# A change to a kernel

A Trainium2 kernel in raw Bass. Each change is traced through the code before it is run; then its result is given, and at the end why.

## The inputs

From the reference program:

~~~python
D_MODEL = 2048
BATCH = 1
SEQ = 512
DEPTH = 1
DEC_BATCH = 8
DEC_SEQ = 1
PAST_LEN = 256
PAGE_SIZE = 128
HEAD_DIM = 64
N_HEADS = 16
D_ATTN = N_HEADS * HEAD_DIM
D_CONV = D_MODEL - D_ATTN
CONV_W = 3
DIL_STEPS = 128
DILATIONS = (1, 4, 16)
WINDOWS = tuple(DIL_STEPS * d for d in DILATIONS)
W_MAX = max(WINDOWS)
N_BUCKETS = 32
MAX_EXACT = N_BUCKETS // 2
MAX_DIST = W_MAX
D_FF = ((8 * D_MODEL + 2) // 3 + 255) // 256 * 256
D_PLE = 256
EPS = 1e-6
SPLITS = [D_ATTN, 2 * D_ATTN, 3 * D_ATTN, 3 * D_ATTN + D_CONV, 3 * D_ATTN + 2 * D_CONV]
D_IN = 3 * D_ATTN + 3 * D_CONV
kernel_name = "hymba_dilated_swa_shortconv_step"
_drawn_inputs = setup_inputs
def setup_inputs(seed: int = 0) -> dict:
    key = jax.random.key(seed)
    ks = jax.random.split(key, 24)
    f32 = jnp.float32
    nrm = lambda k, shape, s=1.0: jax.random.normal(k, shape, f32) * s
    gain = lambda k, shape: 1.0 + 0.05 * jax.random.normal(k, shape, f32)
    L_buf = min(W_MAX, PAST_LEN)
    return {
        "x_prompt": nrm(ks[0], (BATCH, SEQ, D_MODEL)),
        "x_sample": nrm(ks[1], (DEC_BATCH, DEC_SEQ, D_MODEL)),
        "p_prompt": nrm(ks[2], (DEPTH, BATCH, SEQ, D_PLE)),
        "p_sample": nrm(ks[3], (DEPTH, DEC_BATCH, DEC_SEQ, D_PLE)),
        "cache_k": nrm(ks[4], (DEPTH, DEC_BATCH, L_buf, N_HEADS, HEAD_DIM)),
        "cache_v": nrm(ks[5], (DEPTH, DEC_BATCH, L_buf, N_HEADS, HEAD_DIM)),
        "state_conv": nrm(ks[6], (DEPTH, DEC_BATCH, CONV_W - 1, D_CONV)),
        "rel_bias": nrm(ks[7], (N_BUCKETS, N_HEADS), 0.5),
        "g_mix": gain(ks[8], (DEPTH, D_MODEL)),
        "w_in": nrm(ks[9], (DEPTH, D_MODEL, D_IN), D_MODEL ** -0.5),
        "q_norm": gain(ks[10], (DEPTH, HEAD_DIM)),
        "k_norm": gain(ks[11], (DEPTH, HEAD_DIM)),
        "conv_w": nrm(ks[12], (DEPTH, CONV_W, D_CONV), CONV_W ** -0.5),
        "g_attn_out": gain(ks[13], (DEPTH, D_ATTN)),
        "g_conv_out": gain(ks[14], (DEPTH, D_CONV)),
        "w_out": nrm(ks[15], (DEPTH, D_ATTN + D_CONV, D_MODEL), (D_ATTN + D_CONV) ** -0.5),
        "g_ffn": gain(ks[16], (DEPTH, D_MODEL)),
        "w_gate": nrm(ks[17], (DEPTH, D_MODEL, D_FF), D_MODEL ** -0.5),
        "w_up": nrm(ks[18], (DEPTH, D_MODEL, D_FF), D_MODEL ** -0.5),
        "w_down": nrm(ks[19], (DEPTH, D_FF, D_MODEL), D_FF ** -0.5),
        "g_ple": gain(ks[20], (DEPTH, D_MODEL)),
        "w_ple_gate": nrm(ks[21], (DEPTH, D_MODEL, D_MODEL), D_MODEL ** -0.5),
        "w_ple_proj": nrm(ks[22], (DEPTH, D_PLE, D_MODEL), D_PLE ** -0.5),
    }
def setup_inputs(seed=0):
    import zlib
    import numpy as np
    out = dict(_drawn_inputs(seed))
    spreads = {}
    factors = {'g_ple': 21.502}
    for name, (base, spread) in spreads.items():
        noise = np.random.default_rng([zlib.crc32(name.encode()), seed]).standard_normal(out[name].shape)
        drawn = base * np.exp(spread * noise) if base else spread * noise
        out[name] = __import__('jax').numpy.asarray(drawn.astype(out[name].dtype))
    for name, factor in factors.items():
        out[name] = (out[name] * factor).astype(out[name].dtype)
    return out
~~~

## The kernel

This version passes the check below. Parts that the changes do not touch are left out, as marked.

~~~python
from contextlib import ExitStack
import numpy as np
import concourse.bass as bass
from concourse import mybir
F32 = mybir.dt.float32
F32R = mybir.dt.float32r
ALU = mybir.AluOpType
ACT = mybir.ActivationFunctionType
X = mybir.AxisListType.X
P = 128
D_MODEL, SEQ, DEC, PAST = 2048, 512, 8, 256
HEADS, HD = 16, 64
# ... lines 13 to 19 left out
T = SEQ + DEC
HALF = T // 2
KT = D_MODEL // P
KA = D_ATTN // P
KC = D_CONV // P
QB = SEQ // P
# ... lines 26 to 40 left out
KINDS = (V_, K_, Q_, H_, C_, B_)
PAIR_UNITS = 2 * len(KINDS)
U_CONV = KA * PAIR_UNITS
# ... lines 44 to 52 left out
T_CONV = KA * len(KINDS)
T_ATTN = T_CONV + KT
# ... lines 55 to 61 left out
SQ_X = 0
SQ_CONV = SQ_X + 2 * (KC + KA - 1)
SQ_ATTN = SQ_X + 2 * (KC + KA)
SQ_FFN = SQ_ATTN
SQ_PLE = SQ_FFN + 2 * KT
N_X, N_CONV, N_ATTN, N_FFN, N_PLE = range(1, 6)
CONSTANTS = 13
# ... lines 69 to 75 stand in the diff
def bucket_table():
    dist = SEQ - 1 - np.arange(BIAS_W)
    n = np.maximum(dist, 1)
    large = MAX_EXACT + (np.log(n.astype(np.float32) / MAX_EXACT)
# ... lines 80 to 99 left out
def build(nc, cache_k, cache_v, state_conv, rel_bias, w_in, w_out, w_down, w_ple_gate, w_gate, w_up,
# ... lines 101 to 103 left out
    skew_dram = nc.dram_tensor("skew_dram", (HEADS, P, SEQ), F32, kind="Internal").ap()
    row_dram = nc.dram_tensor("row_dram", (KA, DEC, 2, ROW_W), F32, kind="Internal").ap()
    h_dram = nc.dram_tensor("h_dram", (P, KT, T), F32, kind="Internal").ap()
    f_dram = nc.dram_tensor("f_dram", (P, FT, 2, T), F32, kind="Internal").ap()
    ctx = ExitStack()
    def sem(name):
        return ctx.enter_context(nc.semaphore(name))
# ... lines 111 to 118 left out
    rstd = sb("rstd", [P, T])
    gsq = sb("gsq", [P, T])
    tmp = sb("tmp", [P, 4, T])
# ... lines 122 to 131 left out
    hid = sb("hid", [P, KT, T], scope=lower)
# ... lines 133 to 139 left out
    v_t = sb("v_t", [P, T], scope=mix)
    k_t = sb("k_t", [P, T], scope=mix)
    q_t = sb("q_t", [P, T], scope=mix)
# ... lines 143 to 194 left out
    after = ExitStack()
# ... lines 196 to 200 left out
    def halves(tile):
        return tile.rearrange("p (h t) -> p h t", h=2)
# ... lines 203 to 234 left out
    aux = ctx.enter_context(nc.psum_tensor("aux", [P, 4, 512], F32))
    BANK_S, BANK_D, BANK_T, BANK_O = range(4)
# ... lines 237 to 240 left out
    def first_to(u):
        return aux[:, BANK_T, 0:HALF] if u == 2 else bank(BANK_OF[u])
    def acc_of(slot):
        return acc[:, slot, :, 0:HALF]
    spare = aux[:, BANK_T:BANK_O + 1, 0:HALF]
    aux_sum = (aux.rearrange("p b f -> p (b f)")[:, 0:2 * (1024 - HALF)]
# ... lines 247 to 251 left out
    s_read = sem("product_read")
    s_x = sem("operand_tile_split")
    s_xhi = sem("operand_hi_written")
    l_table, l_state = sem("table_landed"), sem("state_landed")
# ... lines 256 to 262 stand in the diff
    s_qk, s_cols = sem("qk_normed"), sem("sample_cols")
    s_qkhi, s_khi2, s_qk2 = sem("qk_hi"), sem("k_hi_doubled"), sem("qk_split")
    s_nat, s_vhi, s_v2 = sem("v_transposed"), sem("v_hi"), sem("v_split")
    s_u, s_tap, s_conv = sem("u_ready"), sem("conv_tap"), sem("conv_ready")
    s_ident, s_sqs, s_zero, s_pad = (sem("identity_cleared"), sem("squares_step"), sem("squares_cleared"),
# ... lines 268 to 281 left out
    s_xspread = sem("first_rstd_transposed")
    s_xwide = sem("first_rstd_spread")
    s_wv = sem("cached_values_times_prob")
    s_nsum, s_nroot, s_ninv = sem("norm_summed"), sem("norm_root"), sem("norm_rstd")
    l_res = [sem(f"residual_landed{i}") for i in range(2)]
    s_h = sem("h_tile_summed")
# ... lines 288 to 310 left out
    def _(sp):
# ... lines 312 to 317 left out
        def load_x(g):
            sp.dma_start(hid[:, g * XP:(g + 1) * XP, :], x_tiles[:, g * XP:(g + 1) * XP, :]).then_inc(l_x[g], 16)
        def pair(at, j, first=False):
# ... lines 321 to 332 stand in the diff
        for part, m0 in enumerate((KT // 2, 0)):
            with sp.Fori(0, 2) as i:
                at = Span(U_CONV + part * KT // 2, 4, i)
# ... lines 336 to 414 left out
    def _(pe):
# ... lines 416 to 448 left out
        def attention(a, g, final=False):
# ... lines 450 to 474 left out
            if g <= 7:
# ... lines 476 to 482 left out
                out, q = aux[:, BANK_S, 0:(qb + 1) * P], q_both[e][:, qb * P:(qb + 1) * P]
# ... lines 484 to 486 left out
            if g in (1, 2):
# ... lines 488 to 491 left out
                for b in range(4):
                    n = 4 * (g - 1) + b
                    done = nc.tensor.transpose(aux[:, BANK_D, b * P:(b + 1) * P],
                                               qkv_s[:, 0, n:n + 1].broadcast_to([P, P]), ident[:, :])
                done.then_inc(s_qb, 1)
            if g == 5:
                pe.wait_ge(s_key, 4 * a + 4)
                for t in range(KCACHE):
                    nc.tensor.transpose(aux[0:2 * DEC, BANK_D, t * P:(t + 1) * P], key_sc[:, t, :], ident[:, :])
                mm(aux[0:2 * DEC, BANK_D, PAST:PAST + 1], kq_pair[:, :, :], ones[:, 0:1],
                   start=True, stop=True).then_inc(s_str, 1)
            if g == 7:
                pe.wait_ge(s_row, 5 * a + 5)
                mm(aux[:, BANK_D, KCACHE * 2 * DEC:(KCACHE + 1) * 2 * DEC], ones[0:2 * DEC, :], new_diag[:, :],
                   start=True, stop=True)
                for t in range(KCACHE):
                    done = nc.tensor.transpose(aux[:, BANK_D, t * 2 * DEC:(t + 1) * 2 * DEC],
                                               row[:, t * P:(t + 1) * P], ident[0:2 * DEC, 0:2 * DEC])
                done.then_inc(s_str, 1)
            if g == 9:
                if not final:
                    pe.wait_ge(s_root, 2 * a + 3)
                pe.wait_ge(s_wv, 3 * a + 3)
                for b in range(DEC):
                    done = mm(aux[:, BANK_D, b:b + 1], kv[:, KCACHE * b, :], ones[:, 0:1], start=True, stop=True)
                done.then_inc(s_spv, 1)
        def heads(j, a, g):
            if g == 8:
                if a is not None:
                    pe.wait_ge(s_biased, 8 * a + 8)
                    pe.wait_ge(s_pc, a + 1)
                else:
                    pe.wait_ge(s_xwide, 1)
# ... lines 525 to 527 left out
                pe.wait_ge(s_root, 2 * j + 1)
                pe.wait_ge(s_sq, 2 * j + 2)
                spread_sum(headsum, sq).then_inc(s_ssq, 1)
            if g == 10:
# ... lines 532 to 538 stand in the diff
                done.then_inc(s_nat, 1)
            if g == 11 and a is not None:
                pe.wait_ge(s_out, 4 * a + 2)
        def pair(at, j, a):
            for g in range(PAIR_UNITS):
                n = g // 2
                if g % 2 == 0 and (a is not None or n >= 2):
# ... lines 546 to 556 stand in the diff
                                            ident[:, :])
                    nc.tensor.transpose(aux[:, BANK_D, 0:DEC], gsq[0:DEC, QB:QB + 1].broadcast_to([DEC, P]),
                                        ident[0:DEC, 0:DEC]).then_inc(s_xspread, 1)
                if a is not None:
                    attention(a, g)
# ... lines 562 to 564 left out
        for h in range(2):
            done = mm(aux[0:HEADS, BANK_S + h, 0:BIAS_W // 2], rel[:, :],
# ... lines 567 to 569 left out
        with pe.Fori(0, KA - 1) as a:
            pair(Span(PAIR_UNITS, PAIR_UNITS, a), a + 1, a)
        at = Span(U_CONV)
        for i in range(2):
            pe.wait_ge(s_read, T_CONV + i - 1)
            unit(at, i, mixed, range(KC - 1), i, True, False, (s_x, KT + 1) if i == 0 else None, signal=False)
        unit(at, 0, mixed, (KC - 1,), 0, False, True, (s_x, KT + KC), n0=KC - 1)
        pe.wait_ge(s_sqs, SQ_CONV)
# ... lines 578 to 581 left out
        pe.wait_ge(s_ninv, N_CONV)
        pe.wait_ge(s_biased, 8 * (KA - 1))
        for b in range(QB):
            nc.tensor.transpose(aux[:, BANK_S, b * P:(b + 1) * P], gsq[:, b:b + 1].broadcast_to([P, P]), ident[:, :])
        nc.tensor.transpose(aux[:, BANK_D, 0:DEC], gsq[0:DEC, QB:QB + 1].broadcast_to([DEC, P]),
                            ident[0:DEC, 0:DEC]).then_inc(s_wide, 1)
        for i in range(2, KT):
            if i == 2:
                pe.wait_ge(s_v2, KA)
                pe.wait_ge(s_o, 2 * (KA - 1))
                unit(at, i, mixed, range(KC), None, True, True, to=spare)
                pe.wait_ge(s_wide, 2)
# ... lines 594 to 604 stand in the diff
            at = Span(U_ATTN, 4, i)
            for b in range(4):
                pe.wait_ge(s_read, i * 4 + (T_ATTN + b - 1))
                unit(at, b, mixed, range(KC, KT), b % 2, True, True, (s_x, KT + KC + 1) if b == 0 else None)
# ... lines 609 to 620 left out
        def first_products(at):
            for u in range(4):
                pe.wait_ge(s_wlo, at.count(u))
                if u in (0, 3):
                    pe.wait_ge(s_read, T_D - 1 + u // 3)
# ... lines 626 to 676 left out
        for b in range(4):
# ... lines 678 to 681 left out
            else:
                pe.wait_ge(s_read, T_D + b - 1)
            unit(Span(U_D), b, *down_units(0, 0), b % 2, True, True,
                 between=(lambda n: pe.wait_ge(l_f0[n], 16)) if b == 0 else None)
        with pe.Fori(1, KT // 4) as i:
            for b in range(4):
                pe.wait_ge(s_read, i * 4 + (T_D + b - 1))
                unit(Span(U_D, 4, i), b, *down_units(0, 0), b % 2, True, True)
        for c in range(1, CHUNKS):
            pe.wait_ge(l_f[c], 16 * sum(DOWN[c]))
            with pe.Fori(0, KT // 2) as i:
                at = Span(U_CHUNK[c], 4, i)
                for b in range(2):
                    pe.wait_ge(s_read, i * 2 + (T_D + c * KT + b - 1))
# ... lines 696 to 699 left out
        for i in range(KT // PT):
            pe.wait_ge(s_wlo, at.count(i))
            for n in range(PT):
# ... lines 703 to 705 left out
                pe.wait_ge(s_read, T_PLE + m - 1)
# ... lines 707 to 715 left out
        pe.wait_ge(s_sqs, SQ_PLE)
        spread_sum(ones, acc_h).then_inc(s_nsum, 1)
        def gate(i):
            at = Span(U_GATE, 4, i)
            for b in range(2):
                pe.wait_ge(s_read, i * 2 + (T_GATE + b - 1))
# ... lines 722 to 726 left out
    def _(act):
# ... lines 728 to 733 left out
        def root_of(tile, width):
            return on(halves(tile[:, :]), aux_sum, ACT.Sqrt, bias=EPS, scale=1.0 / width)
        def attention(a, g):
            if 1 <= g <= 8:
                c = g - 1
                w = (c % QB + 1) * P
                act.wait_ge(s_pt, 8 * a + (c + 1))
                if c >= 2:
                    act.wait_ge(s_pv, 4 * a + c // 2)
                on(pthi[:, 0:c % QB + 1, c % 2, :], aux[:, BANK_T, 0:w].rearrange("p (k f) -> p k f", f=P), ACT.Copy
                   ).then_inc(s_pthi, 1)
            if g <= 7:
                w = (g % QB + 1) * P
                act.wait_ge(s_nmax, 8 * a + (g + 1))
                on(prob[:, g % 2, 0:w], prob[:, g % 2, 0:w], ACT.Exp, bias=stats[:, 0:1],
                   accum_out=stats[:, 1:2]).then_inc(s_exp, 1)
            if g == 5:
                act.wait_ge(s_row, 5 * a + 2)
                on(row[:, :], row[:, :], ACT.Exp, bias=row_stats[:, 0:1], accum_out=row_stats[:, 1:2]
                   ).then_inc(s_sexp, 1)
        def q_hi(j):
            act.wait_ge(s_qk, 2 * j + 2)
            on(q_both[0][0:HD, :], q_t[0:HD, 0:SEQ], ACT.Copy)
            on(q_both[1][HD:P, :], q_t[HD:P, 0:SEQ], ACT.Copy).then_inc(s_qkhi, 1)
        def heads(j, a, g, last):
            if g == 7:
                if a is not None:
# ... lines 761 to 767 stand in the diff
                if a is not None:
                    act.wait_ge(s_qk, 2 * j)
                root_of(qk_rstd, HD).then_inc(s_root, 1)
                act.wait_ge(s_read, 6 * j + 3)
                on(sq[:, :], q_t[:, :], ACT.Square).then_inc(s_sq, 1)
                act.wait_ge(s_qk, 2 * j + 1)
                if a is not None:
                    act.wait_ge(s_score, 8 * a + 8)
                for e in range(2):
                    rows = slice(e * HD, (e + 1) * HD)
                    done = on(k_hi2[rows, e, :], k_t[rows, 0:SEQ], ACT.Copy)
                done.then_inc(s_qkhi, 1)
                for e in range(2):
                    rows = slice((1 - e) * HD, (2 - e) * HD)
                    done = on(k_hi2[rows, e, :], k_t[e * HD:(e + 1) * HD, 0:SEQ], ACT.Copy)
# ... lines 783 to 786 left out
            if g == 10:
                act.wait_ge(s_nat, j + 1)
                if a is not None:
                    act.wait_ge(s_pv, 4 * a + 4)
                    act.wait_ge(s_v2, j)
                on(vhi[:, :, :], aux[:, BANK_T, :].rearrange("p (b f) -> p b f", b=QB), ACT.Copy).then_inc(s_vhi, 1)
                if not last:
                    q_hi(j)
# ... lines 795 to 804 stand in the diff
                       ).then_inc(s_nroot, 1)
                if a is not None:
                    attention(a, g)
# ... lines 808 to 812 left out
                        conv_hi(c)
        def conv_hi(c):
            operand_hi(c, hid[:, KA + c, :], ROWS["conv"] + c).then_inc(s_xhi, 1)
# ... lines 816 to 822 stand in the diff
        for t in range(KT):
            if t % XP == 0:
                act.wait_ge(l_x[t // XP], 16)
            operand_hi(t, hid[:, t, :], ROWS["mix"] + t).then_inc(s_xhi, 1)
            if t == 4:
                act.wait_ge(s_table, 1)
                on(bias_sb.rearrange("h (a w) -> h a w", a=2), aux[0:HEADS, BANK_S:BANK_D + 1, 0:BIAS_W // 2], ACT.Copy
# ... lines 830 to 834 left out
        def square_x(t):
            if t > 2:
                act.wait_ge(s_xadd, t - 2)
            on(x_sum if t == 0 else tmp[:, t % 2, :], hid[:, t, :], ACT.Square).then_inc(s_xsq, 1)
        pair(FIRST, 0, None)
        with act.Fori(0, KA - 2) as a:
            pair(Span(PAIR_UNITS, PAIR_UNITS, a), a + 1, a)
        pair(Span((KA - 1) * PAIR_UNITS), KA - 1, KA - 2, last=True)
# ... lines 843 to 845 left out
        for i in range(KT):
            if i == 0:
                act.wait_ge(s_nsum, N_CONV)
                on(gsq[:, 0:QB], aux[:, BANK_D, 0:QB], ACT.Sqrt, bias=EPS, scale=1.0 / D_CONV)
                on(gsq[0:DEC, QB:QB + 1], aux[0:DEC, BANK_D, QB:QB + 1], ACT.Sqrt, bias=EPS, scale=1.0 / D_CONV
                   ).then_inc(s_nroot, 1)
# ... lines 852 to 866 stand in the diff
            w = 7 * r + v
            nn = it * 4 + r
            if v == 0:
# ... lines 870 to 882 left out
        def half_scaled(p):
# ... lines 884 to 887 left out
            on(b12[:, p % 2, :], hid[:, 2 * p, HALF:T], ACT.Copy, scale=cols[:, g0:g0 + 1]).then_inc(s_b12, 1)
# ... lines 889 to 891 left out
        def odd_hi(p):
            g1 = ROWS["ffn"] + 2 * p + 1
            return on(part_hi(p, 1, 3), halves(hid[:, 2 * p + 1, :]), ACT.Copy, scale=cols[:, g1:g1 + 1])
# ... lines 895 to 899 left out
        def square_h(i):
# ... lines 901 to 903 left out
            on(acc_h if i == 0 else gsq[:, :], hid[:, i, :], ACT.Square).then_inc(s_hsq, 1)
# ... lines 905 to 931 left out
        def gate_up(at, it, r, fresh=False, last=False):
# ... lines 933 to 935 left out
            for u in range(7):
# ... lines 937 to 961 left out
                if first and u == 4:
                    act.wait_ge(s_nsum, N_FFN)
                    root_of(rstd, D_MODEL).then_inc(s_nroot, 1)
# ... lines 965 to 986 left out
        def first_copy(i, b):
            m = i * 4 + b
            act.wait_ge(s_unit, m + (U_D + 1))
            on(halves(hid[:, m, :]), acc_of(b % 2), ACT.Copy).then_inc(s_read, 1)
# ... lines 991 to 998 left out
        for c in range(1, CHUNKS):
# ... lines 1000 to 1004 left out
            with act.Fori(0, KT // 2) as i:
# ... lines 1006 to 1008 left out
                for b in range(2):
                    split(at, HILO + 2 + b)
                    if c == CHUNKS - 1:
                        m = i * 2 + b
                        act.wait_ge(s_read, i * 2 + (T_PLE - KT + b + 1))
# ... lines 1014 to 1018 left out
        root_of(rstd, D_MODEL).then_inc(s_nroot, 1)
        def gate(i, last_turn=False):
            at = Span(U_GATE, 4, i)
            for b in range(2):
                if not last_turn:
                    split(at, HILO + 2 * b)
                act.wait_ge(s_read, i * 2 + (T_GATE + b + 1))
# ... lines 1026 to 1032 left out
    def _(dve):
        V = nc.vector
# ... lines 1035 to 1038 left out
        def scaled(out, slot, by, source=None):
            return V.tensor_tensor(halves(out), acc_of(slot) if source is None else source, halves(by[:, :]), ALU.mult)
# ... lines 1041 to 1043 left out
        def attention(a, g, final=False):
            if 1 <= g <= 8:
# ... lines 1046 to 1048 left out
                V.tensor_tensor(ptlo[:, 0:c % QB + 1, c % 2, :], aux[:, BANK_T, 0:w].rearrange("p (k f) -> p k f", f=P),
                                pthi[:, 0:c % QB + 1, c % 2, :].bitcast(F32), ALU.subtract).then_inc(s_pt2, 1)
            if g == 5 or g == 9:
                e = (g - 5) // 4
                dve.wait_ge(s_pv, 4 * a + 2 * (e + 1))
                V.tensor_copy(hid[e * HD:(e + 1) * HD, a, 0:SEQ], aux[e * HD:(e + 1) * HD, BANK_O, :]).then_inc(s_o, 1)
            if g <= 7:
# ... lines 1056 to 1062 left out
                V.scalar_tensor_tensor(buf, aux[:, BANK_S, 0:w], HD ** -0.5, skew[:, e, SEQ - w:SEQ],
                                       ALU.mult, ALU.add).then_inc(s_biased, 1)
                dve.wait_ge(s_biased, 8 * a + (g + 1))
                V.tensor_reduce(stats[:, 0:1], buf, X, ALU.max, negate=True).then_inc(s_nmax, 1)
            if g <= 7:
                buf = prob[:, g % 2, 0:(g % QB + 1) * P]
                dve.wait_ge(s_exp, 8 * a + (g + 1))
                V.reciprocal(stats[:, 2:3], stats[:, 1:2]).then_inc(s_rden, 1)
                dve.wait_ge(s_rden, 8 * a + (g + 1))
                V.tensor_scalar(buf, buf, stats[:, 2:3], None, ALU.mult).then_inc(s_prob, 1)
# ... lines 1073 to 1079 left out
            if g == 3:
# ... lines 1081 to 1085 left out
                V.tensor_tensor(kq_s[:, :], qkv_s[:, 0, :], qkv_s[:, 1, :], ALU.mult).then_inc(s_key, 1)
                dve.wait_ge(s_key, 4 * a + 3)
                V.tensor_tensor(kq_pair[:, :, :], kq_s[:, :].unsqueeze(2).broadcast_to([P, DEC, 2]),
                                half_mask[:, :].unsqueeze(1).broadcast_to([P, DEC, 2]), ALU.mult).then_inc(s_key, 1)
            if g == 5:
                dve.wait_ge(l_row, 16 * a + 16)
                dve.wait_ge(s_str, 2 * a + 1)
                V.scalar_tensor_tensor(row[:, :], aux[0:2 * DEC, BANK_D, 0:ROW_W], HD ** -0.5, row_bias[:, :],
                                       ALU.mult, ALU.add).then_inc(s_row, 1)
                dve.wait_ge(s_row, 5 * a + 1)
                V.tensor_reduce(row_stats[:, 0:1], row[:, :], X, ALU.max, negate=True).then_inc(s_row, 1)
            if g == 6:
                dve.wait_ge(s_sexp, a + 1)
                V.reciprocal(row_stats[:, 2:3], row_stats[:, 1:2]).then_inc(s_row, 1)
                dve.wait_ge(s_row, 5 * a + 3)
                V.tensor_scalar(row[:, :], row[:, :], row_stats[:, 2:3], None, ALU.mult).then_inc(s_row, 1)
                dve.wait_ge(s_row, 5 * a + 4)
                V.tensor_scalar(new_diag[:, :], ident[0:2 * DEC, 0:2 * DEC], row[:, PAST:PAST + 1], None,
                                ALU.mult).then_inc(s_row, 1)
            if g == 7:
                dve.wait_ge(s_str, 2 * a + 2)
                V.tensor_copy(p_cols.rearrange("p t c -> p (t c)"), aux[:, BANK_D, 0:3 * 2 * DEC]).then_inc(s_pc, 1)
                dve.wait_ge(s_pc, a + 1)
                dve.wait_ge(l_vc, 16 * a + 16)
                for t in range(KCACHE):
                    V.tensor_tensor(cached(t), cached(t), p_cols[:, t, :].rearrange("p (b e) -> p b e", b=DEC)
                                    .unsqueeze(3).broadcast_to([P, DEC, 2, HD]), ALU.mult).then_inc(s_wv, 1)
                dve.wait_ge(s_wv, 3 * a + 2)
                V.tensor_tensor(cached(0), cached(0), cached(1), ALU.add).then_inc(s_wv, 1)
            if g == 8:
                V.tensor_tensor(out_s[:, :, :], qkv_s[:, 2, :].unsqueeze(2).broadcast_to([P, DEC, 2]),
                                p_cols[:, KCACHE, :].rearrange("p (b e) -> p b e", b=DEC), ALU.mult).then_inc(s_out, 1)
            if g == 10:
                dve.wait_ge(s_out, 4 * a + 1)
                dve.wait_ge(s_spv, a + 1)
                if not final:
                    dve.wait_ge(s_root, 2 * a + 4)
                V.tensor_tensor(out_s[:, :, :], out_s[:, :, :],
                                aux[:, BANK_D, 0:DEC].unsqueeze(2).broadcast_to([P, DEC, 2]), ALU.add).then_inc(s_out, 1)
                dve.wait_ge(s_out, 4 * a + 2)
                for e in range(2):
                    V.tensor_copy(hid[e * HD:(e + 1) * HD, a, SEQ:T], out_s[e * HD:(e + 1) * HD, :, e]).then_inc(s_out, 1)
        def cached(t):
            return kv.rearrange("p (b t) (e d) -> p t b e d", t=KCACHE, e=2)[:, t, :, :, :]
        def keys_times_q(e):
            part = kv.rearrange("p (b t) f -> p b t f", t=KCACHE)[:, 4 * e:4 * e + 4, :, :]
            return V.tensor_tensor(part, part, aux[:, BANK_D, :].rearrange("p (b f) -> p b f", b=4)
                                   .unsqueeze(2).broadcast_to([P, 4, KCACHE, P]), ALU.mult)
        def norm_q(j, a):
            norm_head(q_t, ROWS["q"], 2 * j + 1)
            V.tensor_copy(qkv_s[:, 0, :], q_t[:, SEQ:T]).then_inc(s_cols, 1)
            if a is not None:
                dve.wait_ge(s_out, 4 * a + 1)
            V.tensor_copy(qkv_s[:, 2, :], v_t[:, SEQ:T]).then_inc(s_cols, 1)
        def q_lo(j):
            dve.wait_ge(s_qkhi, 2 * j + 2)
            for e in range(2):
                rows, others = slice(e * HD, (e + 1) * HD), slice((1 - e) * HD, (2 - e) * HD)
                done = V.tensor_tensor(q_both[e][others, :], q_t[rows, 0:SEQ], q_both[e][rows, :].bitcast(F32),
                                       ALU.subtract)
            done.then_inc(s_qk2, 1)
        def v_lo(j):
            dve.wait_ge(s_vhi, j + 1)
# ... lines 1149 to 1170 stand in the diff
            if g == 1:
                dve.wait_ge(s_unit, 12 * j + 2)
                if a is None:
                    V.tensor_copy(halves(v_t[:, :]), acc_of(0)).then_inc(s_read, 1)
                else:
                    dve.wait_ge(d_v, 16 * j)
                    scaled(v_t[:, :], 0, rstd).then_inc(s_read, 1)
            if g == 3:
                dve.wait_ge(s_unit, 12 * j + 4)
                if a is None:
                    V.tensor_copy(halves(k_t[:, :]), acc_of(1)).then_inc(s_read, 1)
                else:
                    dve.wait_ge(d_k, 16 * j)
# ... lines 1184 to 1196 stand in the diff
                    dve.wait_ge(s_conv, j)
                scaled(conv[:, :], 1, rstd).then_inc(s_read, 1)
            if g == 9:
                dve.wait_ge(s_unit, 12 * j + 10)
                scaled(gate_t[:, :], 0, rstd).then_inc(s_read, 1)
                dve.wait_ge(s_read, 6 * j + 5)
                if a is not None:
                    dve.wait_ge(d_u, 16 * j)
                V.tensor_tensor(u_t[:, 2:2 + T], conv[:, :], gate_t[:, :], ALU.mult).then_inc(s_u, 1)
                if not last:
                    norm_q(j, a)
            if g == 8:
                norm_head(k_t, ROWS["k"], 2 * j)
                V.tensor_copy(qkv_s[:, 1, :], k_t[:, SEQ:T]).then_inc(s_cols, 1)
                dve.wait_ge(s_qkhi, 2 * j + 1)
                for e in range(2):
                    rows, others = slice(e * HD, (e + 1) * HD), slice((1 - e) * HD, (2 - e) * HD)
                    for to in (rows, others):
                        done = V.tensor_tensor(k_lo2[to, e, :], k_t[rows, 0:SEQ], k_hi2[rows, e, :].bitcast(F32),
# ... lines 1216 to 1221 left out
            if g == 11:
                dve.wait_ge(s_unit, 12 * j + 12)
                scaled(gate_t[:, :], 1, rstd).then_inc(s_read, 1)
# ... lines 1225 to 1227 left out
                dve.wait_ge(s_read, 6 * j + 6)
                dve.wait_ge(s_tap, 5 * j + 5)
                V.tensor_tensor(hid[:, j + KA, :], conv[:, :], gate_t[:, :], ALU.mult).then_inc(s_conv, 1)
        def conv_taps(j, a):
# ... lines 1232 to 1234 left out
            if a is None:
                dve.wait_ge(s_pad, 1)
            dve.wait_ge(s_u, j + 1)
            V.tensor_scalar(conv[:, :], u_t[:, 2:2 + T], tap(2), None, ALU.mult).then_inc(s_tap, 1)
            for n, t in enumerate((1, 0)):
                dve.wait_ge(s_tap, 5 * j + (2 * n + 1))
                V.scalar_tensor_tensor(conv[:, 0:SEQ], u_t[:, t:t + SEQ], tap(t), conv[:, 0:SEQ],
                                       ALU.mult, ALU.add).then_inc(s_tap, 1)
                V.scalar_tensor_tensor(conv[:, SEQ:T], old[:, :, t], tap(t), conv[:, SEQ:T],
                                       ALU.mult, ALU.add).then_inc(s_tap, 1)
        def norm_head(tile, gain, n):
            dve.wait_ge(s_root, n + 1)
            V.reciprocal(qk_rstd[:, :], qk_rstd[:, :]).then_inc(s_inv, 1)
            dve.wait_ge(s_inv, n + 1)
            V.scalar_tensor_tensor(tile[:, :], tile[:, :], cols[:, gain:gain + 1], qk_rstd[:, :],
                                   ALU.mult, ALU.mult).then_inc(s_qk, 1)
            dve.wait_ge(s_qk, n + 1)
        def pair(at, j, a, last=False):
            for g in range(PAIR_UNITS):
                if not (last and g == PAIR_UNITS - 1):
                    split(at, g + HILO)
                if a is not None:
                    attention(a, g)
# ... lines 1258 to 1261 left out
            if last:
                conv_lo(KC - 1)
                split(at, PAIR_UNITS - 1 + HILO)
# ... lines 1265 to 1286 left out
        with dve.Fori(0, KA - 2) as a:
            pair(Span(PAIR_UNITS, PAIR_UNITS, a), a + 1, a)
        pair(Span((KA - 1) * PAIR_UNITS), KA - 1, KA - 2, last=True)
        at = Span(U_CONV)
        for i in range(KT):
            m = (KA + i) % KT
            if i == 0:
                dve.wait_ge(s_nroot, N_CONV)
                V.reciprocal(gsq[:, 0:QB], gsq[:, 0:QB])
                V.reciprocal(gsq[0:DEC, QB:QB + 1], gsq[0:DEC, QB:QB + 1]).then_inc(s_ninv, 1)
                dve.wait_ge(s_wide, 1)
                V.tensor_copy(rstd[:, 0:SEQ], aux[:, BANK_S, :])
                V.tensor_copy(rstd[:, SEQ:T], aux[:, BANK_D, 0:DEC]).then_inc(s_wide, 1)
# ... lines 1300 to 1302 left out
            dve.wait_ge(s_unit, U_CONV + i + 1)
            if i > 0:
                dve.wait_ge(s_h, i)
# ... lines 1306 to 1320 stand in the diff
            if i == KT - 1:
                dve.wait_ge(s_nroot, N_ATTN)
                V.reciprocal(rstd_attn[:, :], rstd_attn[:, :]).then_inc(s_ninv, 1)
# ... lines 1324 to 1359 left out
        def parts_added(p):
# ... lines 1361 to 1367 left out
            V.scalar_tensor_tensor(to[1], hid[:, 2 * p, 0:HALF], g0, half, ALU.mult, ALU.subtract
# ... lines 1369 to 1390 left out
        def square_added(m):
# ... lines 1392 to 1394 left out
            V.tensor_tensor(acc_h, acc_h, gsq[:, :], ALU.add).then_inc(s_hsum, 1)
        V.tensor_scalar(odd_minus[:, :], cols[:, ROWS["ffn"]:ROWS["ffn"] + KT].rearrange("p (n a) -> p n a", a=2)[:, :, 1],
                        -1.0, None, ALU.mult).then_inc(s_minus, 1)
        dve.wait_ge(s_ninv, N_ATTN)
        dve.wait_ge(s_minus, 1)
        for m in range(KT):
            dve.wait_ge(s_unit, m + (U_ATTN + 1))
            dve.wait_ge(s_h, m + KT)
            scaled(act_t[:, :], m % 2, rstd_attn).then_inc(s_read, 1)
            dve.wait_ge(s_read, m + (T_ATTN + 1))
# ... lines 1405 to 1438 left out
        def hidden_last(i, gate_set):
            dve.wait_ge(s_sc, i * 2 + 2)
            dve.wait_ge(s_f, i * 3 + 1)
            V.tensor_tensor(gate_set, gate_set, up_t[:, :, :], ALU.mult).then_inc(s_f, 1)
# ... lines 1443 to 1445 left out
        def gate_up(at, it, r, fresh=False, last=False):
# ... lines 1447 to 1451 left out
            for u in range(7):
# ... lines 1453 to 1463 left out
                if u == 5:
# ... lines 1465 to 1467 left out
                    V.tensor_tensor(tile[:, 1, HALF:T], bank(X_), v25_t, ALU.add).then_inc(s_ev, 1)
                    dve.wait_ge(s_ev, it * 24 + (6 * r + 3))
                    V.tensor_tensor(tile[:, 1, 0:HALF], bank(W_), v3_t, ALU.add).then_inc(s_ev, 1)
                if u == 6:
                    V.tensor_tensor(tile[:, 0, HALF:T], bank(Y_), v25_t, ALU.subtract).then_inc(s_ev, 1)
                    if first:
                        dve.wait_ge(s_nroot, N_FFN)
                        V.reciprocal(rstd[:, :], rstd[:, :]).then_inc(s_ninv, 1)
                        dve.wait_ge(s_ninv, N_FFN)
# ... lines 1477 to 1490 left out
                if r % 2 == 1 and u == 1:
                    dve.wait_ge(s_sig, i + 1)
                    V.tensor_tensor(gate_set, gate_set, sig_t[:, :, :], ALU.mult).then_inc(s_f, 1)
# ... lines 1494 to 1510 left out
        for c in range(1, CHUNKS):
# ... lines 1512 to 1516 left out
            def down_pair(c, i, final=False):
# ... lines 1518 to 1520 left out
                for b in range(2):
# ... lines 1522 to 1525 left out
                    else:
                        dve.wait_ge(s_read, m + (T_D + (c - 1) * KT + 1))
                    V.tensor_tensor(halves(hid[:, m, :]), acc_of(b), halves(hid[:, m, :]), ALU.add).then_inc(s_read, 1)
                    split(at, HILO + 2 + b)
                    if c == 1:
                        dve.wait_ge(s_read, m + (T_D + KT + 1))
# ... lines 1532 to 1535 left out
            def ple_lo(m):
                slot = slots_b[:, bass.ds(m + 1, 1), :, :].squeeze(1)
                dve.wait_ge(s_xhi, m + (2 * KT + 1))
                V.scalar_tensor_tensor(slot[:, 1, :], hid[:, m, :], cols[:, bass.ds(m + ROWS["ple"], 1)],
                                       slot[:, 0, :].bitcast(F32), ALU.mult, ALU.subtract).then_inc(s_x, 1)
# ... lines 1541 to 1547 left out
        for u in range(KT // PT):
            for n in range(PT):
# ... lines 1550 to 1554 left out
                V.tensor_copy(halves(proj[:, m, :]), acc_of(m % 2)).then_inc(s_read, 1)
# ... lines 1556 to 1560 left out
        dve.wait_ge(s_nroot, N_PLE)
        V.reciprocal(rstd[:, :], rstd[:, :]).then_inc(s_ninv, 1)
        dve.wait_ge(s_ninv, N_PLE)
        def gate(i, first_turn=False, last_turn=False):
            at = Span(U_GATE, 4, i)
            for b in range(2):
# ... lines 1567 to 1570 left out
                scaled(res[:, 0, :], b, rstd).then_inc(s_read, 1)
# ... lines 1572 to 1574 left out
                V.tensor_tensor(res[:, 1, :], proj[:, m, :], act_t[:, :], ALU.mult).then_inc(s_y, 1)
# ... lines 1576 to 1584 left out
    def _(pool):
# ... lines 1586 to 1588 left out
        def add_squares(total, tile, before):
            pool.wait_ge(s_sqs, before)
            G.tensor_tensor(gsq[:, :], tile, tile, ALU.mult).then_inc(s_sqs, 1)
            pool.wait_ge(s_sqs, before + 1)
            G.tensor_tensor(total, total, gsq[:, :], ALU.add).then_inc(s_sqs, 1)
# ... lines 1594 to 1605 left out
        def attention(a, fresh=False):
            load_values(a)
            if fresh:
                store_skew(8, 10)
                store_skew(10, 12)
            pool.wait_ge(s_row, 5 * a + 1)
            apart()
            load_bias(a + 1)
            if fresh:
                store_skew(12, 14)
            pool.wait_ge(s_spv, a + 1)
            apart()
            load_keys(a + 1)
            if fresh:
                store_skew(14, 16)
            pool.wait_ge(s_biased, 8 * a + 8)
            apart()
            if fresh:
                pool.wait_ge(d_skew, 16 * 4)
            load_skew(a + 1)
            pool.wait_ge(s_o, 2 * a + 2)
            pool.wait_ge(s_out, 4 * a + 4)
            add_squares(acc_attn, hid[:, a, :], 4 * a + (SQ_X + 2))
        def store_rows(j):
            pool.wait_ge(s_read, 6 * j + 1)
            apart()
            pool.dma_start(v_tiles[:, bass.ds(j, 1), :].squeeze(1), v_t[:, :]).then_inc(d_v, 16)
            pool.wait_ge(s_qk, 2 * j + 1)
            apart()
            pool.dma_start(k_tiles[:, bass.ds(j, 1), :].squeeze(1), k_t[:, :]).then_inc(d_k, 16)
            pool.wait_ge(s_u, j + 1)
            apart()
            pool.dma_start(u_tail[:, bass.ds(j, 1), :].squeeze(1), u_t[:, SEQ:T + 2]).then_inc(d_u, 16)
# ... lines 1639 to 1647 left out
        def store_skew(first, last):
            shifted = bias_dram[first:last, P - 1:P - 1 + SEQ]
            shifted = bass.AP(tensor=shifted.tensor, offset=shifted.offset,
                              ap=[[BIAS_W, last - first], [-1, P], [1, SEQ]])
# ... lines 1652 to 1661 left out
        pool.wait_ge(s_const, CONSTANTS)
        pool.wait_ge(s_xspread, 1)
        for n in range(1, 4):
# ... lines 1665 to 1671 stand in the diff
        def pair(a, fresh=False):
            attention(a, fresh)
            store_rows(a + 1)
# ... lines 1675 to 1680 left out
        for i in range(KT):
            if i < 2:
                pool.wait_ge(s_conv, KC)
            else:
                pool.wait_ge(s_h, i - 1)
# ... lines 1686 to 1692 stand in the diff
        pool.wait_ge(d_v, 16 * KA)
        pool.wait_ge(d_k, 16 * KA)
        pool.wait_ge(d_u, 16 * KA)
        for m in range(KT):
# ... lines 1697 to 1733 left out
        with pool.Fori(0, KT) as m:
            pool.wait_ge(s_read, m + (T_PLE - KT + 1))
# ... lines 1736 to 1787 left out
~~~

## The check

Each version is built for the chip and then run in the instruction-level simulator with its race detector on. The run must end, and the outputs must be finite and agree with the reference within bounds. A version can fail by a data race, a semaphore race, a deadlock, NaN or inf, wrong values, a read of memory that it has not written, or a refusal by the build. The simulator fills memory that was never written with NaN and refuses most reads of bytes that still belong to an earlier tile.

## Change 1, to the kernel above

~~~diff
--- before.py
+++ after.py
@@ -69,7 +69,7 @@
 PIECES = 8
 XP = KT // PIECES
 START_SPLITS = (1, 8)
-X_SQUARES = (range(0, 5), range(5, 10), range(10, KT))
+X_SQUARES = (range(0, 4), range(4, 8), range(8, 12), range(12, KT))
 X_OF = (0, 3, 1, 4, 5, 6, 2)
 Z_, X_, Y_, W_ = (0, 0), (0, 1), (1, 0), (1, 1)
 BANK_OF = (Z_, X_, Z_, Y_, W_, X_, Y_)
@@ -256,7 +256,7 @@
     l_x = [sem(f"x_tiles_landed{g}") for g in range(PIECES)]
     l_gains = sem("gains_landed")
     s_const, s_table, s_bias = sem("constants"), sem("bias_gathered"), sem("bias_rows")
-    s_xsq, s_xadd, s_vk = sem("x_squared"), sem("x_squares_added"), sem("first_vk_scaled")
+    s_xsq, s_xadd, s_vkq = sem("x_squared"), sem("x_squares_added"), sem("first_vkq_scaled")
     d_bias, d_skew, d_rows = sem("bias_stored"), sem("skew_stored"), sem("row_bias_stored")
     d_state = sem("old_state_passed_on")
     s_sq, s_ssq, s_root, s_inv = sem("squared"), sem("heads_summed"), sem("root_ready"), sem("inverse_ready")
@@ -321,12 +321,12 @@
             for n, kind in enumerate(KINDS):
                 load(at, 2 * n, w_in, 0, KU, j + kind // P)
                 if first and n == 0:
-                    load_x(1)
-                    load_x(3)
+                    load_x(2)
                 load(at, 2 * n + 1, w_in, KU, KU, j + kind // P)
                 if first and n == 0:
-                    load_x(5)
-                    load_x(7)
+                    load_x(4)
+                    load_x(6)
+        load_x(0)
         pair(FIRST, 0, first=True)
         with sp.Fori(0, KA - 1) as a:
             pair(Span(PAIR_UNITS, PAIR_UNITS, a), a + 1)
@@ -532,7 +532,7 @@
                 if a is not None:
                     pe.wait_ge(s_pt2, 8 * a + 8)
                 else:
-                    pe.wait_ge(s_vk, 2)
+                    pe.wait_ge(s_vkq, 3)
                 pe.wait_ge(s_read, 6 * j + 3)
                 for b in range(QB):
                     done = nc.tensor.transpose(aux[:, BANK_T, b * P:(b + 1) * P], v_t[:, b * P:(b + 1) * P], ident[:, :])
@@ -546,11 +546,11 @@
                     pe.wait_ge(s_read, 6 * j + (n - 1))
                 unit(at, g, mixed, range(g % 2 * KU, (g % 2 + 1) * KU), n % 2, g % 2 == 0, g % 2 == 1,
                      (s_x, g * KU + 1) if a is None and g < 2 else None)
-                if a is None and g == 2:
+                if a is None and g == 5:
                     pe.wait_ge(s_bias, 1)
                     pe.wait_ge(s_xadd, KT - 1)
                     column_sums(x_sum).then_inc(s_nsum, 1)
-                if a is None and g == 4:
+                if a is None and g == 6:
                     pe.wait_ge(s_ninv, N_X)
                     for b in range(QB):
                         nc.tensor.transpose(aux[:, BANK_S, b * P:(b + 1) * P], gsq[:, b:b + 1].broadcast_to([P, P]),
@@ -594,11 +594,9 @@
             else:
                 pe.wait_ge(s_read, T_CONV + i - 1)
                 unit(at, i, mixed, range(KC), i % 2, True, True)
-            if i == 3:
-                pe.wait_ge(s_read, T_CONV + 3)
-            if 2 <= i <= PAIR_UNITS + 1:
-                attention(KA - 1, i - 2, final=True)
-            if i == 14:
+            if 3 <= i <= PAIR_UNITS + 2:
+                attention(KA - 1, i - 3, final=True)
+            if i == KT - 1:
                 pe.wait_ge(s_sqs, SQ_ATTN)
                 spread_sum(ones, acc_attn).then_inc(s_nsum, 1)
         with pe.Fori(0, 4) as i:
@@ -761,7 +759,7 @@
                     act.wait_ge(s_ssq, 2 * j)
                 act.wait_ge(s_read, 6 * j + 3)
                 if a is None:
-                    act.wait_ge(s_vk, 2)
+                    act.wait_ge(s_vkq, 3)
                 on(sq[:, :], k_t[:, :], ACT.Square).then_inc(s_sq, 1)
             if g == 8:
                 act.wait_ge(s_ssq, 2 * j + 1)
@@ -795,10 +793,10 @@
         def pair(at, j, a, last=False):
             for g in range(PAIR_UNITS):
                 split(at, g + HILO)
-                if a is None and g < 3:
+                if a is None and g < 4:
                     for t in X_SQUARES[g]:
                         square_x(t)
-                if a is None and g == 3:
+                if a is None and g == 5:
                     act.wait_ge(s_nsum, N_X)
                     on(gsq[:, 0:QB], aux[:, BANK_D, 0:QB], ACT.Sqrt, bias=EPS, scale=1.0 / D_MODEL)
                     on(gsq[0:DEC, QB:QB + 1], aux[0:DEC, BANK_D, QB:QB + 1], ACT.Sqrt, bias=EPS, scale=1.0 / D_MODEL
@@ -816,7 +814,7 @@
         def operand_hi(m, source, gain):
             return on(mixed(m)[:, 0, :], source, ACT.Copy, scale=cols[:, gain:gain + 1])
         act.dma_start(cols[:, :], gains).then_inc(l_gains, 16)
-        for g in range(0, PIECES, 2):
+        for g in range(1, PIECES, 2):
             act.dma_start(hid[:, g * XP:(g + 1) * XP, :], x_tiles[:, g * XP:(g + 1) * XP, :]).then_inc(l_x[g], 16)
         act.dma_start(state_t[:, :, :], old_state).then_inc(l_state, 16)
         act.wait_ge(l_gains, 16)
@@ -852,15 +850,15 @@
             split(at, i + HILO)
             if i == 1:
                 q_hi(KA - 1)
-            if 2 <= i <= PAIR_UNITS + 1:
-                attention(KA - 1, i - 2)
+            if 3 <= i <= PAIR_UNITS + 2:
+                attention(KA - 1, i - 3)
             if i < KA - 1:
                 operand_hi(KC + i, hid[:, i, :], ROWS["attn"] + i).then_inc(s_xhi, 1)
-            if i == 12:
+            if i == 13:
                 act.wait_ge(s_o, 2 * KA)
                 act.wait_ge(s_out, 4 * KA)
                 operand_hi(KT - 1, hid[:, KA - 1, :], ROWS["attn"] + KA - 1).then_inc(s_xhi, 1)
-            if i == 14:
+            if i == KT - 1:
                 act.wait_ge(s_nsum, N_ATTN)
                 root_of(rstd_attn, D_ATTN).then_inc(s_nroot, 1)
         def block_hi(at, it, r, v):
@@ -1149,22 +1147,13 @@
             V.tensor_tensor(vlo[:, :, :], aux[:, BANK_T, :].rearrange("p (b f) -> p b f", b=QB),
                             vhi[:, :, :].bitcast(F32), ALU.subtract).then_inc(s_v2, 1)
         def heads(j, a, g, last):
-            if a is None and g < 3:
+            if a is None and g < 4:
                 for t in X_SQUARES[g]:
                     if t > 0:
                         dve.wait_ge(s_xsq, t + 1)
                         if t > 1:
                             dve.wait_ge(s_xadd, t - 1)
                         V.tensor_tensor(x_sum, x_sum, tmp[:, t % 2, :], ALU.add).then_inc(s_xadd, 1)
-            if a is None and g == 3:
-                dve.wait_ge(s_nroot, N_X)
-                V.reciprocal(gsq[:, 0:QB], gsq[:, 0:QB])
-                V.reciprocal(gsq[0:DEC, QB:QB + 1], gsq[0:DEC, QB:QB + 1]).then_inc(s_ninv, 1)
-            if a is None and g == 4:
-                dve.wait_ge(s_xspread, 1)
-                V.tensor_copy(rstd[:, 0:SEQ], aux[:, BANK_S, :])
-                V.tensor_copy(rstd[:, SEQ:T], aux[:, BANK_D, 0:DEC]).then_inc(s_xwide, 1)
-                dve.wait_ge(s_xwide, 1)
             if a is None and g == 5:
                 dve.wait_ge(d_bias, 16)
                 V.memset(u_t[:, 0:2], 0.0).then_inc(s_pad, 1)
@@ -1184,13 +1173,22 @@
                     scaled(k_t[:, :], 1, rstd).then_inc(s_read, 1)
             if g == 5:
                 dve.wait_ge(s_unit, 12 * j + 6)
-                if a is not None:
+                if a is None:
+                    V.tensor_copy(halves(q_t[:, :]), acc_of(0)).then_inc(s_read, 1)
+                    dve.wait_ge(s_nroot, N_X)
+                    V.reciprocal(gsq[:, 0:QB], gsq[:, 0:QB])
+                    V.reciprocal(gsq[0:DEC, QB:QB + 1], gsq[0:DEC, QB:QB + 1]).then_inc(s_ninv, 1)
+                else:
                     dve.wait_ge(s_qkhi, 2 * j)
-                scaled(q_t[:, :], 0, rstd).then_inc(s_read, 1)
-                if a is None:
-                    dve.wait_ge(s_read, 2)
-                    for tile in (v_t, k_t):
-                        V.tensor_tensor(tile[:, :], tile[:, :], rstd[:, :], ALU.mult).then_inc(s_vk, 1)
+                    scaled(q_t[:, :], 0, rstd).then_inc(s_read, 1)
+            if a is None and g == 6:
+                dve.wait_ge(s_xspread, 1)
+                V.tensor_copy(rstd[:, 0:SEQ], aux[:, BANK_S, :])
+                V.tensor_copy(rstd[:, SEQ:T], aux[:, BANK_D, 0:DEC]).then_inc(s_xwide, 1)
+                dve.wait_ge(s_xwide, 1)
+                dve.wait_ge(s_read, 3)
+                for tile in (k_t, q_t, v_t):
+                    V.tensor_tensor(tile[:, :], tile[:, :], rstd[:, :], ALU.mult).then_inc(s_vkq, 1)
             if g == 7:
                 dve.wait_ge(s_unit, 12 * j + 8)
                 if a is not None:
@@ -1306,15 +1304,17 @@
             scaled(act_t[:, :], i % 2, rstd, spare if i == 2 else None).then_inc(s_read, 1)
             dve.wait_ge(s_read, T_CONV + i + 1)
             dve.wait_ge(l_res[i % 2], 16 * (i // 2 + 1))
+            if i == KT - 1:
+                dve.wait_ge(s_sqs, SQ_CONV + 1)
             V.tensor_tensor(hid[:, m, :], act_t[:, :], res[:, i % 2, :], ALU.add).then_inc(s_h, 1)
             if i == 0:
                 split(at, HILO)
                 norm_q(KA - 1, KA - 2)
             if i == 1:
                 q_lo(KA - 1)
-            if 2 <= i <= PAIR_UNITS + 1:
-                attention(KA - 1, i - 2, final=True)
-            if i < KA - 1 or i == 12:
+            if 3 <= i <= PAIR_UNITS + 2:
+                attention(KA - 1, i - 3, final=True)
+            if i < KA - 1 or i == 13:
                 t = min(i, KA - 1)
                 dve.wait_ge(s_xhi, KT + KC + t + 1)
                 operand_lo(KC + t, hid[:, t, :], ROWS["attn"] + t).then_inc(s_x, 1)
@@ -1665,7 +1665,7 @@
             pool.wait_ge(s_unit, 4 + n)
             store_skew(2 * n, 2 * n + 2)
         pool.dma_start(old_passed, state_conv[0, :, 1, :]).then_inc(d_state, 16)
-        pool.wait_ge(s_vk, 2)
+        pool.wait_ge(s_vkq, 3)
         store_rows(0)
         pool.wait_ge(s_conv, 1)
         add_squares(acc_conv, hid[:, KA, :], SQ_X)
@@ -1686,7 +1686,7 @@
             pool.dma_start(res[:, i % 2, :], x_tiles[:, (KA + i) % KT, :]).then_inc(l_res[i % 2], 16)
             if i == 6:
                 load_values(KA - 1)
-            if i == 12:
+            if i == KT - 1:
                 pool.wait_ge(s_o, 2 * KA)
                 pool.wait_ge(s_out, 4 * KA)
                 add_squares(acc_attn, hid[:, KA - 1, :], SQ_CONV)
~~~

### Trace

1. The hunks, in order.
- `X_SQUARES` becomes four ranges of four tiles.
- `s_vk` is renamed `s_vkq` and now counts three scalings.
- SP issues x pieces 0, 2, 4, 6.
- PE g=10 waits `s_vkq` 3. Column sums move from g=2 to g=5, and the gsq transposes from g=4 to g=6.
- PE final attention runs at i=3..14, a wait at i==3 goes, and `spread_sum` moves to i=15.
- ACT: the `s_vkq` wait, squares over g<4, the root at g=5, odd x pieces, attention at i-3, the last operand at i=13, the root at i=15.
- DVE: four square groups; reciprocal at g=5; rstd copied and k, q, v scaled at g=6; q copied raw; an `s_sqs` wait at i=15; attention at i-3.
- Pool: `s_vkq` 3, and the last add_squares at i=15.

2. Input loads. KT=16 and PIECES=8 give XP=2. ACT issues `range(1, PIECES, 2)`, that is 1, 3, 5, 7. SP issues 0, then 2, then 4 and 6. Every `l_x[g]` gets 16 exactly once, and ACT waits `l_x[t // XP]` before each tile. No piece is lost or doubled.

3. Squares. The ranges are 0-3, 4-7, 8-11 and 12-15. ACT writes `tmp[:, t % 2, :]` after `s_xadd >= t - 2`. At t=3 it needs 1, the add of t=1, which used the same slot. At t=12 it needs 10, while DVE g=2 ends with 11. At t=15 it needs 13, the add of slot 1's t=13, inside the same group. DVE ends at 15 = KT-1. Could the groups block each other? ACT's g=3 group needs only DVE up to g=2 and then in-group adds. DVE's g=1 and g=3 waits on s_unit 2 and 4 come after its adds, and PE's units 0 to 3 have no s_read wait, since n is below 2. No cycle there.

4. Does the first norm chain deadlock? PE at g=5 runs unit 5, then waits s_bias 1 and `s_xadd` 15 (DVE g=3), then increments s_nsum. ACT g=5 waits s_nsum after its split and increments s_nroot. DVE g=5 waits d_bias, then s_unit 6, copies q (s_read=3), waits s_nroot, and increments s_ninv. PE g=6 runs unit 6, needing s_read >= 2 (n=3), then waits s_ninv, already reachable. DVE g=6 waits s_xspread, which PE gives at g=6. ACT g=7 waits `s_vkq` 3 from DVE g=6. PE unit 8 needs s_read 3, and heads g=8 waits s_xwide. Each link points backwards.

5. DVE's d_bias wait now stands before s_ninv, while Pool waits s_xspread. Might the bias store sit behind that Pool wait? The loop after it starts at `store_skew(2 * n, ...)` with n=1, so heads 0-2 of bias_dram are read earlier, and bias_dram must be written before that. The store lines are left out, but its place ahead of s_xspread follows from this. Pool's s_unit waits of 5, 6, 7 are met by units PE runs anyway.

6. Is rstd, or an unscaled tile, read early? Pair 0's v, k and q copies are all raw. The first use of rstd is `dve.wait_ge(s_read, 3)` and the three products, after `s_xwide`. g=7's `scaled(conv...)` follows that wait. Same-engine read-after-write on VectorE needs a semaphore according to the Trainium skill's VectorE page; s_read 3 covers the raw tiles, s_xwide the copied rstd.

7. Readers of the scaled tiles. ACT squares k after `s_vkq` 3, and q later on the same queue. PE transposes v after 3. Pool's store_rows(0) follows 3. DVE's norm_head waits s_root, which follows ACT's squares, so k and q are complete. `qkv_s[:, 2, :]` copies v at g=9; the root it waited on followed `s_vkq` 3, so the last product, v, is covered too.

8. PSUM in the first chain. ACT read the bias out of S and D before s_bias. Column sums reach BANK_D, ACT reads them, and PE overwrites BANK_D at g=6 only after s_ninv, which follows s_nroot. DVE reads S and D after s_xspread, and PE's next use waits s_xwide. acc slot 0 is refilled by unit 8 after s_read 3. No bank is shared at once.

9. x_sum now lives until PE g=5. Its definition is left out. If it shared k_t, the g=3 copy would damage it, for the s_nroot wait that stood before that copy is gone. The q copy waits only unit 6, ahead of the sums. The printed lines show no such sharing; tmp has four slots and the squares use two. This stays an open doubt, without a printed line against it.

10. Removed wait at PE i==3. It guarded DVE's i=2 read of spare (T and O, s_read T_CONV+3) against attention. Now attention g=0 runs at i=3, its printed output being BANK_S. g=1, whose transposes feed BANK_T, runs at i=4 after `pe.wait_ge(s_read, T_CONV + i - 1)` = T_CONV+3. That is the same value, so the guard survives in another line. S and D are free after s_wide 2.

11. Final attention order. All three engines use g=i-3. g=9 falls at i=12, g=10 at i=13, g=11 at i=14. ACT's operand at i=13 waits s_o 16 and s_out 32; DVE gives s_out 32 in g=10 at i=13, before its own s_xhi wait. Good.

12. Pool at i=6 calls load_values with inner waits left out. If they await the cached-key work, its last printed s_key increment is in DVE g=3, now i=6, and DVE i=6 needs only res 6, issued before. Residual 7 is needed a turn later. No cycle on that reading.

13. hid[:, 7, :] is overwritten at DVE i=15, since m=(8+15)%16=7. Its readers on other engines are ACT's operand_hi (DVE waited s_xhi at i=13) and Pool's square. Pool i=15 waits s_h 14 (DVE i=13), issues res, waits s_o and s_out, then squares, raising s_sqs to SQ_CONV+1. DVE waits exactly that. The second Pool step reads gsq, not hid. DVE's l_res wait is met because the load precedes the squares.

14. PE i=15 waits SQ_ATTN = SQ_X+32 = SQ_CONV+2 after unit 15. Pool needs nothing of unit 15, and DVE i=15 needs unit 15 and SQ_CONV+1. aux_sum covers S and D. Their last DVE reads (scores, and `aux[:, BANK_D, 0:DEC]` in g=10) precede s_out 32, which Pool awaited. ACT i=15 takes the root after s_nsum, and later gsq writers follow it.

15. Weighing. Every printed dependency closes. The riskiest new access is DVE's overwrite of hid tile 7 against Pool's later square, closed by `dve.wait_ge(s_sqs, SQ_CONV + 1)`. The remaining doubts are x_sum's hidden placement and load_values' hidden waits. The forecast is a pass.

Verdict before the run: it passes the check (chance of passing: 81 in 100).

### Result

The version passed the check.

## Why change 1 passed

A near version failed with a data race:

~~~text
RaceCondition: Single-core race (core 0)
WRITE(hid) without proper synchronization with prior op READ(hid) which is Pool instruction #124, but this WRITE is only synchronized with Pool instructions through #106.
Prior Instruction I-10866 :  PL TensorTensor wait:S[squares_step]>=30 out=[dt.float32@gsq_set:[[520, 128], [1, 520]]] in=[dt.float32@hid_set+3640:[[8320, 128], [1, 520]], dt.float32@hid_set+3640:[[8320, 128], [1, 520]]] op=AluOpType.mult  update:S[squares_step]++1
[cut]
~~~

From that version to this one:

~~~diff
--- before.py
+++ after.py
@@ -1305,4 +1305,6 @@
             dve.wait_ge(s_read, T_CONV + i + 1)
             dve.wait_ge(l_res[i % 2], 16 * (i // 2 + 1))
+            if i == KT - 1:
+                dve.wait_ge(s_sqs, SQ_CONV + 1)
             V.tensor_tensor(hid[:, m, :], act_t[:, :], res[:, i % 2, :], ALU.add).then_inc(s_h, 1)
             if i == 0:
~~~

The easiest place to break is `hid` tile 7. DVE at i = 15 has m = (8 + 15) % 16 = 7 and overwrites it with the residual sum, while Pool squares the same tile in `add_squares(acc_attn, hid[:, KA - 1, :], SQ_CONV)`.

In the passing kernel that call stood at i = 12. The loads for turns 13 to 15 came after it on Pool's queue, behind its inner wait for the first square, so the DVE `l_res` wait for turn 15 also covered the read. After the change the call stands at `i == KT - 1`, after the load for turn 15, so `l_res` no longer covers it.

The added `dve.wait_ge(s_sqs, SQ_CONV + 1)` does. Only the first of the two steps reads `hid`, and it raises `s_sqs` from 30 to 31. No cycle arises: Pool needs `s_h` 14, `s_o` 16 and `s_out` 32, all given by DVE turn 13.

The near version lacks only this wait. Its message names a `hid` write against the Pool read at `hid_set+3640`, which is 7 × 520, with `squares_step` >= 30, which is SQ_CONV.

On a chip. No chip run of this version is shown, and a pass in the simulator leaves that open.

The trace in hindsight. The forecast was right. Step 13 decided it: tile 7, Pool's square, `SQ_CONV + 1`, and the residual load issued before the square; the near version's message confirms that pair. It did not say what had protected the tile before, namely the later loads queued behind the square at i = 12. One detail is wrong: step 5 concludes from the loop that heads 0-2 are read earlier, but the loop with n = 1 starts at `store_skew(2, 4)`, so that leaves only heads 0 and 1 to an earlier `store_skew`. The step's conclusion does not depend on this. Step 5 also rests on left-out lines: the earlier store of those heads is inferred, as is where the bias is stored. Steps 8, 9, 12 and 14 also lean on unprinted text: the raising of `s_bias`, the placement of `x_sum`, the waits inside `load_values`, and the rest of `aux_sum`. The pass settles, in the simulator, the two open doubts about `x_sum` and `load_values`.

To carry over. When a read on one engine is moved later past a DMA issue on the same queue, check whether the overwriting engine's wait on that DMA was what ordered the overwrite after the read; if so, it needs another wait that covers the read, such as one on the reader's own completion semaphore.
